# A change to a kernel

A Trainium2 kernel in raw Bass. Each change is traced through the code before it is run; then its result is given, and at the end why.

## The inputs

From the reference program:

~~~python
D_MODEL = 1024
BATCH = 1
SEQ = 256
DEPTH = 2
MEM_LEN = 256
EPS = 1e-6
N_BRANCH = 4
BRANCH_W = 256
CONV_W = 3
GLA_HEADS = 4
GLA_DK = 64
GLA_DV = 64
GLA_RANK = 16
GLA_TAU = 16.0
GLA_CHUNK = 64
S5_GROUP = 16
S5_GROUPS = BRANCH_W // S5_GROUP
S5_STATE = 64
S5_DT_MIN = 1e-3
S5_DT_MAX = 1e-1
DSA_HEADS = 4
DSA_HEAD_DIM = 64
IDX_HEADS = 8
IDX_DIM = 32
DSA_TOPK = 256
Q_BLOCK = 128
ROPE_THETA = 500000.0
ROPE_FRAC = 4
X_HEADS = 4
X_HEAD_DIM = 128
N_GROUPS = 4
EXPERTS_PER_GROUP = 4
N_EXPERTS = N_GROUPS * EXPERTS_PER_GROUP
TOPK_IN_GROUP = 2
D_FF_EXPERT = 512
IN_SPLITS = (
    BRANCH_W, BRANCH_W, BRANCH_W,
    GLA_HEADS * GLA_DK, GLA_HEADS * GLA_DK, GLA_HEADS * GLA_DV,
    GLA_HEADS * GLA_DV, GLA_RANK,
    BRANCH_W,
    DSA_HEADS * DSA_HEAD_DIM, DSA_HEAD_DIM, DSA_HEAD_DIM,
    IDX_HEADS * IDX_DIM, IDX_DIM, IDX_HEADS,
    N_BRANCH * D_MODEL,
)
D_IN = sum(IN_SPLITS)
kernel_name = 'hybrid_gated_conv_gla_s5_dsa_hmoe'
~~~

The reference program's inputs, by name, type and shape:

~~~text
x: float32 [1, 256, 1024]
mem: float32 [1, 256, 1024]
positions: int32 [1, 256]
norm_mix: float32 [2, 1024]
w_in: float32 [2, 1024, 6840]
conv_w: float32 [2, 3, 256]
conv_b: float32 [2, 256]
gla_a_up: float32 [2, 16, 256]
gla_a_b: float32 [2, 256]
gla_norm: float32 [2, 256]
s5_lambda_re: float32 [2, 16, 64]
s5_lambda_im: float32 [2, 16, 64]
s5_log_dt: float32 [2, 16]
s5_b_re: float32 [2, 16, 64, 16]
s5_b_im: float32 [2, 16, 64, 16]
s5_c_re: float32 [2, 16, 16, 64]
s5_c_im: float32 [2, 16, 16, 64]
s5_d: float32 [2, 256]
s5_w_glu: float32 [2, 256, 256]
s5_b_glu: float32 [2, 256]
w_branch: float32 [2, 4, 256, 1024]
w_out: float32 [2, 1024, 1024]
norm_cross: float32 [2, 1024]
w_cq: float32 [2, 1024, 512]
w_ckv: float32 [2, 1024, 1024]
w_co: float32 [2, 512, 1024]
norm_ffn: float32 [2, 1024]
w_route_group: float32 [2, 1024, 4]
b_route_group: float32 [2, 4]
w_route_expert: float32 [2, 1024, 16]
b_route_expert: float32 [2, 16]
w_e_gate: float32 [2, 16, 1024, 512]
w_e_up: float32 [2, 16, 1024, 512]
w_e_down: float32 [2, 16, 512, 1024]
norm_mem: float32 [1024]
norm_final: float32 [1024]
~~~

## The kernel

This version passes the check below. Parts that the changes do not touch are left out, as marked.

~~~python
from contextlib import ExitStack
import numpy as np
import concourse.bass as bass
from concourse import mybir
# ... lines 5 to 10 stand in the diff
D = 1024
S = 256
TB = S // P
KD = D // P
L = 2
EPS = 1e-6
W = 256
PI = float(np.pi)
# ... lines 19 to 21 left out
NS = 3
SLOT = KD * 512
N_EXP = 16
# ... lines 25 to 28 left out
         "g4", "g5", "g6", "g7", "br23", "wo0", "wo1", "cq", "co"]
MIX_COLS = {"m5": (D_K, GATES), "m3": (S_U, D_K), "m1": (C_C, G_K), "m2": (G_K, G_R),
            "m4": (G_R, S_U), "m0": (C_H, C_C)}
# ... lines 32 to 38 stand in the diff
    params=1, sp_in=1, sp_out=1, sp2_in=1, sp2_out=1, bt_mm=1, ct_mm=1, bc_ev=2, b2_ready=1,
    u_mm=1, st_ready=1, dl_mm=3, dl_ev=3, mx=2, ex=2, p_ready=1, pt_mm=3, pt_ev=3,
    o_mm=2, o_sq=2, o_ms=1, o_rt=1, o_done=1, sr=1, od_mm=1, od_ev=1, ybt_mm=1, ybt_ev=1,
    e_in=1, e_tab=1, bu_mm=8, bu_ev=8, zin=8, z_out=8, xs=8, yk=8, s5y=1, gelu=1, glu_mm=1, glu_ev=1, yc=1,
# ... lines 43 to 50 stand in the diff
    with ExitStack() as ctx:
        def sb(name, shape, dt=F32):
            return ctx.enter_context(nc.sbuf_tensor(name, shape, dt))
        sems = {}
        def sem(name):
            if name not in sems:
                sems[name] = ctx.enter_context(nc.semaphore(name))
            return sems[name]
        bank = [ctx.enter_context(nc.psum_tensor(f"bank{i}", [P, 512], F32)) for i in range(8)]
        ring = sb("ring", [P, NS, SLOT])
        x = sb("x", [P, TB, D])
# ... lines 62 to 74 stand in the diff
        mc_j = sb("mc_j", [P, 1], I32)
        pos_i = sb("pos_i", [P, TB], I32)
        pos_f = sb("pos_f", [P, TB])
# ... lines 78 to 83 left out
        g_fm = sb("g_fm", [P, 4, KD])
# ... lines 85 to 91 left out
        s5_c = sb("s5_c", [P, 2, 2, 64])
        s5_d = sb("s5_d", [P, 2])
        b_glu = sb("b_glu", [P, 2])
# ... lines 95 to 100 stand in the diff
        ki4 = sb("ki4", [P, TB, 4, 32])
        rp = sb("rp", [P, 4, TB, 32])
        qTd = sb("qTd", [P, 2, S])
# ... lines 104 to 112 left out
        pT = sb("pT", [P, 3, 4, P])
# ... lines 114 to 136 left out
        E = sb("E", [P, 2, 8, S])
# ... lines 138 to 148 left out
        Ef = E[:].rearrange("p r t s -> p (r t s)")
        qTx = Ef[:, 0:1024].rearrange("p (h s) -> p h s", h=4)
        oTx = Ef[:, 1024:2048].rearrange("p (h s) -> p h s", h=4)
# ... lines 152 to 165 stand in the diff
                self.e, self.name, self.n, self.l, self.base = eng, name, 0, None, 0
                self.own = sem(name + "_steps")
            def link(self, ins):
                ins.then_inc(self.own, 1)
                self.n += 1
                self.e.wait_ge(self.own, self.base + self.n)
                if self.name in ("pool", "pe"):
                    self.settle()
            def enter(self, l, stride):
                self.l, self.before, self.stride = l, self.n, stride
                self.base, self.n = l * stride + self.n, 0
            def leave(self):
                assert self.n < self.stride, (self.name, self.n)
                self.e.sem_inc(self.own, self.stride - self.n)
                self.base, self.n, self.l = L * self.stride + self.before, 0, None
            def done(self, ins, name, times=1):
                ins.then_inc(sem(name), 1)
                produced[name] = produced.get(name, 0) + times
            def need(self, name, k):
                per = PER[name]
                l = self.l if self.l is not None else L
# ... lines 187 to 206 stand in the diff
                return ap.rearrange("o (p k) n -> p (o k) n", p=P)
            one = bass.ds(l, 1)
            if name in MIX_COLS:
                a, b = MIX_COLS[name]
                return k_tiles(w_in[one, :, a:b]), KD, b - a
            if name[0] == "g":
                a = GATES + int(name[1:]) * 512
                return k_tiles(w_in[one, :, a:a + 512]), KD, 512
            if name.startswith("ckv"):
                a = int(name[3]) * 512
                return k_tiles(T["w_ckv"][one, :, a:a + 512]), KD, 512
            if name.startswith("br"):
                i = int(name[2])
                return T["w_branch"][one, i:i + 2].rearrange("o i (j p) n -> p (o i j) n", p=P), 4, D
            if name.startswith("wo"):
                a = int(name[2]) * 512
                return k_tiles(T["w_out"][one, :, a:a + 512]), KD, 512
            if name == "cq":
                return k_tiles(T["w_cq"][one]), KD, 512
            if name == "co":
                return T["w_co"][one].rearrange("o (h p) n -> p (o h) n", p=P), 4, D
        def slot(s, k, n):
            return ring[:, s, 0:k * n].rearrange("p (k n) -> p k n", n=n)
        block = ctx.enter_context(nc.Block())
        @block.sync
        def _(sp_):
            q = Order(sp_, "sp")
            sp_.dma_start(x[:], T["x"].rearrange("o (t p) n -> p (o t) n", p=P)).then_inc(sem("x_loaded"), 16)
# ... lines 235 to 249 stand in the diff
        @block.tensor
        def _(pe):
            q = Order(pe, "pe")
            mm = nc.tensor.matmul
            tr = nc.tensor.transpose
            def chunk(i):
                s = slot_of[i]
                pe.wait_ge(ld[s], q.l * (16 * loads[s]) + 16 * nth[i])
                return s
            def tokens_major(dst, src, w, nk):
                for k in range(nk):
                    ins = mm(dst, src(k), w(k), start=(k == 0), stop=(k == nk - 1))
                return ins
            def transposes(need_h):
                for t in range(TB):
# ... lines 265 to 267 left out
                    for j in range(4):
                        for k in (2 * j, 2 * j + 1):
                            for tb in range(TB):
# ... lines 271 to 277 stand in the diff
            for j in range(4):
                for k in (2 * j, 2 * j + 1):
                    for tb in range(TB):
                        ins = tr(bank[4 + j][:, (k % 2) * S + tb * P:(k % 2) * S + tb * P + P],
                                 h[:, tb, k::KD], ident[:])
                ins.then_inc(sem("m_tp_mm"), 1)
            pe.wait_ge(sem("m_tp_v"), 4)
            with pe.Fori(0, L) as l:
# ... lines 286 to 289 left out
                def feature_major(dst, s, n, c0, m=P, src=hT):
                    w = slot(s, KD, n)
                    for k in range(KD):
                        ins = mm(dst, w[:, k, c0:c0 + m], src[:, k, :], start=(k == 0), stop=(k == KD - 1))
# ... lines 294 to 302 left out
                pe.sem_inc(sem("used"), 1) if False else None
                mark = []
                def used(ins):
                    pass
                q.need("mix_mm", 2)
                q.done(pe, "used") if False else pe.sem_inc(sem("used"), 1)
# ... lines 309 to 316 left out
                pe.sem_inc(sem("used"), 1)
# ... lines 318 to 323 left out
                pe.sem_inc(sem("used"), 1)
# ... lines 325 to 332 left out
                pe.sem_inc(sem("used"), 1)
# ... lines 334 to 341 left out
                pe.sem_inc(sem("used"), 1)
# ... lines 343 to 349 left out
                pe.sem_inc(sem("used"), 1)
                def gates(g):
# ... lines 352 to 362 left out
                    pe.sem_inc(sem("used"), 1)
# ... lines 364 to 476 left out
                for u, b in ((0, 6), (1, 7), (2, 4)):
                    if b == 4:
                        q.need("o_done", 1)
                    for hd in range(4):
                        src = dl[:, 0, hd * P:hd * P + P] if u == 0 else \
# ... lines 482 to 496 left out
                def cross_keys():
# ... lines 498 to 504 left out
                    pe.sem_inc(sem("used"), 1)
                def cross_values():
# ... lines 507 to 511 left out
                    pe.sem_inc(sem("used"), 1)
# ... lines 513 to 546 left out
                def merge(i):
                    src = (yaT, ybT, ycT, ydT)[i]
# ... lines 549 to 563 left out
                    if i % 2:
                        q.need("mg_mm", i * 4 + 4)
                        pe.sem_inc(sem("used"), 1)
# ... lines 567 to 581 left out
                for nh in range(2):
# ... lines 583 to 591 left out
                    pe.sem_inc(sem("used"), 1)
# ... lines 593 to 601 left out
                pe.sem_inc(sem("used"), 1)
# ... lines 603 to 626 left out
                w = slot(s, 4, D)
                for tb in range(TB):
                    for nh in range(2):
                        for hd in range(4):
                            ins = mm(bank[tb * 2 + nh][:], oTx[:, hd, tb * P:tb * P + P],
                                     w[:, hd, nh * 512:nh * 512 + 512], start=(hd == 0), stop=(hd == 3))
                        q.done(ins, "cy_mm")
                q.need("cy_mm", 4)
                pe.sem_inc(sem("used"), 1)
# ... lines 636 to 638 left out
                for tb in range(TB):
                    for k in range(KD):
                        ins = mm(bank[0][:, tb * 20:tb * 20 + 20], hT[:, k, tb * P:tb * P + P], w_rt[:, k, :],
                                 start=(k == 0), stop=(k == KD - 1))
# ... lines 643 to 677 stand in the diff
            q = Order(act, "act")
            A = nc.scalar.activation
            def copy(dst, src, **kw):
                return A(dst, src, ACT.Copy, **kw)
            act.wait_ge(sem("mem_loaded"), 16)
            for tb in range(TB):
                A(kTx[:].rearrange("p a b -> p (a b)"), h[:, tb, :], ACT.Square,
# ... lines 685 to 687 left out
            A(st[:, 2, :], st[:, 1, :], ACT.Sqrt).then_inc(sem("m_root"), 1)
            act.wait_ge(sem("ang_ready"), 1)
            A(rope_cs[:, 1].rearrange("p t f -> p (t f)"), rr[:, 0, :], ACT.Sin).then_inc(sem("rope_ready"), 1)
            A(rope_cs[:, 0].rearrange("p t f -> p (t f)"), rr[:, 1, :], ACT.Sin).then_inc(sem("rope_ready"), 1)
# ... lines 692 to 708 left out
            with act.Fori(0, L) as l:
# ... lines 710 to 807 left out
                for b in range(2):
                    q.need("cq_mm", b + 1)
                    q.done(copy(qTx[:, 2 * b:2 * b + 2, :].rearrange("p a b -> p (a b)"), bank[b][:]), "cq_ev")
                q.need("cmx", 1)
                for tb in range(TB):
                    for hd in range(4):
                        ins = A(px[:, tb, hd, :], bank[4 + 2 * tb + hd // 2][:, (hd % 2) * S:(hd % 2) * S + S], ACT.Exp,
                                bias=cst[:, 0, tb, hd:hd + 1], scale=128 ** -0.5, accum_out=cst[:, 1, tb, hd:hd + 1])
                q.done(ins, "cex")
                for n in (1, 3):
                    q.need("cpt_mm", n + 1)
                    q.done(copy(pTx[:, n // 2, 2:4, :].rearrange("p a b -> p (a b)"), bank[n][:]), "cpt_a")
                for hp in range(2):
                    q.need("co_mm", hp + 1)
                    q.done(copy(oTx[:, 2 * hp:2 * hp + 2, :].rearrange("p a b -> p (a b)"), bank[4 + hp][:]), "co_ev")
                q.need("cy_ev", 4)
                norm_stats(2)
                norm_evacuate(3, 2)
# ... lines 826 to 837 stand in the diff
            act.wait_ge(sem("f_meansq"), 1)
            A(st[:, 2, :], st[:, 1, :], ACT.Sqrt).then_inc(sem("f_root"), 1)
        @block.gpsimd
        def _(pool):
            q = Order(pool, "pool")
            g = nc.gpsimd
            def load(dst, src, name):
                pool.dma_start(dst, src, allow_slow_non_contiguous=True).then_inc(sem(name), 16)
            load(h[:], T["mem"].rearrange("o (t p) n -> p (o t) n", p=P), "mem_loaded")
            load(pos_i[:], T["positions"].rearrange("o (t p) -> p (o t)", p=P), "pos_loaded")
            load(g_fm[:, 3, :], T["norm_mem"].rearrange("(p k) -> p k", p=P), "gm_loaded")
            q.link(g.memset(ident[:], 0.0))
# ... lines 850 to 855 stand in the diff
                                   base=-64, pattern=[[0, 64]], channel_multiplier=1))
            q.link(g.memset(cneg[:], 0.0))
            q.link(g.affine_select(out=cneg[:], in_=cneg[:], compare_op=ALU.is_ge, fill=NEG, base=0,
                                   pattern=[[-1, P]], channel_multiplier=1))
# ... lines 860 to 864 left out
            q.link(g.memset(mask_b[64:128, 1:2], 1.0))
            g.memset(junk[:], 0.0)
# ... lines 867 to 873 stand in the diff
                def par(dst, src):
                    load(dst, src, "par_loaded")
                par(g_fm[:, 0, :], fm(T["norm_mix"]))
                for i, n in enumerate(("s5_lambda_re", "s5_lambda_im")):
                    par(lam[:, i, :], T[n][one].rearrange("o (t g) s -> (g s) (o t)", g=2))
                for g2 in range(2):
                    par(lam[64 * g2:64 * g2 + 64, 2, :],
                        T["s5_log_dt"][one].rearrange("o (t g) -> g (o t)", g=2)[g2:g2 + 1].broadcast_to([64, 8]))
                for i, n in enumerate(("s5_b_re", "s5_b_im")):
                    par(s5_b[:, i], T[n][one].rearrange("o (t g) s c -> (g s) (o t) c", g=2))
                for i, n in enumerate(("s5_c_re", "s5_c_im")):
                    par(s5_c[:, i], T[n][one].rearrange("o (a g) c s -> (g c) (o a) s", a=2))
                par(g_fm[:, 1, :], fm(T["norm_cross"]))
                par(g_fm[:, 2, :], fm(T["norm_ffn"]))
                par(conv_w[:], T["conv_w"][one].rearrange("o k (j p) -> p (o k) j", p=P))
                par(conv_b[:], jp(T["conv_b"]))
# ... lines 890 to 939 left out
                for t in range(8):
# ... lines 941 to 943 left out
                    g.tensor_tensor(gel[:], zo, bc(E[:, 0:1, t, :], [P, 2, S]), ALU.mult)
                    q.link(g.tensor_tensor(ycT[:], zo, bc(E[:, 1:2, t, :], [P, 2, S]), ALU.mult))
                    q.link(g.tensor_tensor(xb[:, t % 2, 0, :], gel[:, 0, :], ycT[:, 1, :], ALU.subtract))
                    q.done(g.tensor_tensor(xb[:, t % 2, 1, :], gel[:, 1, :], ycT[:, 0, :], ALU.add), "xs")
                    q.need("xs", t + 1)
                for n in range(16):
                    i, tb, nh = n // 4, (n // 2) % 2, n % 2
                    q.need("mg_ev", n + 1)
                    src = gs[:, tb, i % 2, nh * 512:nh * 512 + 512]
                    dst_ = h[:, tb, nh * 512:nh * 512 + 512]
                    if i == 0:
                        q.done(g.tensor_copy(dst_, src), "mg_add")
# ... lines 956 to 963 stand in the diff
            q = Order(dve, "dve")
            v = nc.vector
# ... lines 966 to 974 stand in the diff
            for i in range(8):
                v.memset(invf[:, i:i + 1], float(inv[i]))
            dve.wait_ge(sem("pos_loaded"), 16)
            link(v.tensor_copy(pos_f[:], pos_i[:]))
            link(v.tensor_tensor(ang[:], bc(pos_f[:].unsqueeze(2), [P, TB, 8]),
                                 bc(invf[:].unsqueeze(1), [P, TB, 8]), ALU.mult))
            def reduce_angle(a, r_sin, r_cos, t0, t1):
                magic = 1.5 * 2.0 ** 23
                c1 = 6.28125
                c2 = float(np.float32(2 * np.pi - c1)) if False else 0.0019350051879882812
                c3 = float(2 * np.pi - c1 - c2)
                link(v.tensor_scalar(t0, a, 1.0 / (2 * PI), magic, ALU.mult, ALU.add))
                link(v.tensor_scalar(t0, t0, magic, None, ALU.subtract))
# ... lines 988 to 994 left out
            dve.sem_inc(sem("ang_ready"), 1)
# ... lines 996 to 1004 left out
            for j in range(4):
                dve.wait_ge(sem("m_tp_mm"), j + 1)
                v.tensor_tensor(memT[:, 2 * j:2 * j + 2, :], bank[4 + j][:].rearrange("p (k s) -> p k s", k=2),
                                bc(g_fm[:, 3, 2 * j:2 * j + 2].unsqueeze(2), [P, 2, S]), ALU.mult).then_inc(sem("m_tp_v"), 1)
# ... lines 1009 to 1038 left out
            with dve.Fori(0, L) as l:
# ... lines 1040 to 1042 left out
                s_ = lambda i: sp[:, i, :]
# ... lines 1044 to 1052 left out
                dve.sem_inc(sem("h_free"), 1)
# ... lines 1054 to 1096 left out
                dve.sem_inc(sem("ls_in"), 1)
# ... lines 1098 to 1106 left out
                for n in range(8):
# ... lines 1108 to 1111 left out
                    for i in range(2):
                        hd = n % 4 + 4 * i
                        src = rl[:, n % 2, i * wide:i * wide + wide]
# ... lines 1115 to 1195 left out
                for t in range(8):
# ... lines 1197 to 1200 left out
                    dve.sem_inc(sem("bu_ev"), 1)
# ... lines 1202 to 1216 left out
                for n in range(16):
                    i, tb, nh = n // 4, (n // 2) % 2, n % 2
# ... lines 1219 to 1225 left out
                for n in range(4):
                    nh, tb = n // 2, n % 2
                    q.need("wo_mm", n + 1)
                    xv = x[:, tb, nh * 512:nh * 512 + 512]
# ... lines 1230 to 1242 left out
                for n in (0, 2):
                    q.need("cpt_mm", n + 1)
                    ins = v.tensor_copy(pTx[:, n // 2, 0:2, :].rearrange("p a b -> p (a b)"), bank[n][:])
                    if n == 0:
                        ins.then_inc(sem("cpt_v"), 1)
                    else:
                        ins.then_inc(sem("cpt_v"), 1)
                q.need("cpt_v", 2)
                q.need("cpt_a", 2)
                dve.sem_inc(sem("cpt_ev"), 4)
                for n in range(4):
                    tb, nh = n // 2, n % 2
                    q.need("cy_mm", n + 1)
                    xv = x[:, tb, nh * 512:nh * 512 + 512]
                    q.done(v.tensor_tensor(xv, xv, bank[n][:], ALU.add), "cy_ev")
# ... lines 1258 to 1260 left out
                r_ = lambda i: rx[:, i]
                link(v.tensor_tensor(rt[:], bank[0][:, 0:40].rearrange("p (t n) -> p t n", t=2),
                                     bc(b_rt[:].unsqueeze(1), [P, TB, 20]), ALU.add))
                dve.sem_inc(sem("rt_e1"), 1)
# ... lines 1265 to 1274 left out
                for tb in range(TB):
                    link(v.tensor_tensor(rxx[:, tb], rt[:, tb, 4:20].rearrange("p (g e) -> p g e", g=4),
                                         bc(r_(5)[:, tb, :].unsqueeze(2), [P, 4, 4]), ALU.mult))
                link(v.tensor_tensor(rxx[:, :, 0:2, :], rxx[:, :, 0:2, :], rxx[:, :, 2:4, :], ALU.add))
                link(v.tensor_tensor(r_(8), rxx[:, :, 0, :], rxx[:, :, 1, :], ALU.add))
                first_max(r_(8), r_(0), r_(3), r_(4), r_(9))
                link(v.tensor_tensor(r_(6), r_(8), bc(r_(0)[:, :, 0:1], [P, TB, 4]), ALU.subtract))
                dve.sem_inc(sem("rt_x1"), 1)
                link(v.scalar_tensor_tensor(out=r_(8), in0=r_(9), scalar=NEG, in1=r_(8), op0=ALU.mult, op1=ALU.add))
                first_max(r_(8), r_(0), r_(3), r_(4), r_(10))
                q.need("rt_x2", 1)
                link(v.tensor_tensor(r_(9), r_(9), r_(10), ALU.add))
                link(v.tensor_tensor(r_(7), r_(7), r_(9), ALU.mult))
                link(v.tensor_reduce(r_(0)[:, :, 0], r_(7), AX, ALU.add))
                link(v.tensor_reduce(r_(0)[:, :, 1], r_(2), AX, ALU.add))
                link(v.tensor_tensor(r_(0)[:, :, 2], r_(0)[:, :, 0], r_(0)[:, :, 1], ALU.mult))
                link(v.reciprocal(r_(0)[:, :, 3], r_(0)[:, :, 2]))
                link(v.tensor_tensor(r_(7), r_(7), bc(r_(0)[:, :, 3:4], [P, TB, 4]), ALU.mult))
# ... lines 1293 to 1315 stand in the diff
            dve.wait_ge(sem("f_root"), 1)
            link(v.reciprocal(st[:, 3, :], st[:, 2, :]))
            dve.wait_ge(sem("go_loaded"), 16)
            for tb in range(TB):
                v.scalar_tensor_tensor(out=h[:, tb, :], in0=x[:, tb, :], scalar=st[:, 3, tb:tb + 1], in1=g_out,
                                       op0=ALU.mult, op1=ALU.mult).then_inc(sem("out_ready"), 1)
        for name, n in produced.items():
# ... lines 1323 to 1329 stand in the diff
        's5_w_glu', 's5_b_glu', 'w_branch', 'w_out', 'norm_cross', 'w_cq', 'w_ckv', 'w_co', 'norm_ffn',
        'w_route_group', 'b_route_group', 'w_route_expert', 'b_route_expert', 'w_e_gate', 'w_e_up',
        'w_e_down', 'norm_mem', 'norm_final']
def kernel(**inputs):
# ... lines 1334 to 1336 left out
    arrays, T = {}, {}
    for name in _INS:
        a = np.ascontiguousarray(inputs[name])
        arrays["in_" + name] = a
        T[name] = nc.dram_tensor("in_" + name, a.shape, mybir.dt.from_np(a.dtype), kind="ExternalInput").ap()
    out = nc.dram_tensor("out", (1, S, D), F32, kind="ExternalOutput").ap()
    trunk(nc, T, out)
    r = _run(nc, [arrays], core_ids=[0])
    return r.results[0]["out"]
~~~

## The check

Each version is built for the chip and then run in the instruction-level simulator with its race detector on. The run must end, and the outputs must be finite and agree with the reference within bounds. A version can fail by a data race, a semaphore race, a deadlock, NaN or inf, wrong values, a read of memory that it has not written, or a refusal by the build. The simulator fills memory that was never written with NaN and refuses most reads of bytes that still belong to an earlier tile.

## Change 1, to the kernel above

~~~diff
--- before.py
+++ after.py
@@ -5,6 +5,7 @@
 ALU = mybir.AluOpType
 ACT = mybir.ActivationFunctionType
 F32 = mybir.dt.float32
+F32R = mybir.dt.float32r
 I32 = mybir.dt.int32
 AX = mybir.AxisListType.X
 P = 128
@@ -32,7 +33,7 @@
 ND = len(DENSE)
 NCH = ND + 3 * N_EXP
 PER = dict(
-    used=NCH,
+    used=ND,
     sumsq=6, meansq=3, root=3, h_ready=6, tp_mm=16, tp_v=8, tp_a=8, hg_ready=2,
     mix_mm=12, mix_ev=12, rope=1, sa_mm=3, sa_ev=3, la_mm=1, la_ev=1, ix_mm=8, ix_ev=8, ix_acc=8,
     ls_in=1, ls_ab=1, ls_ex=1, gla_cum=1, gla_exp=1, gla_qk=1, ketok_mm=1, ketok_ev=1, att_mm=2, att_ev=2,
@@ -43,8 +44,14 @@
     u_conv=1, gate_mm=16, gate_ev=16, ckv_mm=4, ckv_ev=4, mg_mm=16, mg_ev=16, mg_add=16,
     wo_mm=4, wo_ev=4, cq_mm=2, cq_ev=2, cl_mm=4, cmx=1, cex=1, cp=1, cpt_mm=4, cpt_ev=4,
     co_mm=2, co_ev=2, cy_mm=4, cy_ev=4, rt_mm=1, rt_e1=1, rt_x1=1, comb=1,
-    gu_mm=64, gu_sg=64, gu_ev=64, dn_mm=64, dn_ev=64, layer_done=1, par_ld=0,
+    hs=1, flag=1, ffn_done=1,
 )
+PER_TURN = dict(split=3, w_hi=12, w_lo=12, w_used=12, pick=1, pickT_mm=1, pickT=1, ga_mm=2, ga_hi=2, ga_lo=2,
+                act_gate=1, hid=1, hidT_mm=1, hidT_hi=1, hidT_lo=1, y_mm=2, y_hi=2, y_lo=2,
+                sc_mm=4, x_acc=4)
+PASSES = 2
+RP = 6
+PIECE = SLOT // 4
 def bc(ap, shape):
     return ap.broadcast_to(shape)
 def trunk(nc, T, out):
@@ -62,13 +69,14 @@
         h = sb("h", [P, TB, D])
         hT = sb("hT", [P, KD, S])
         memT = sb("memT", [P, KD, S])
-        gs = sb("gs", [P, TB, 2, D])
-        kTx = sb("kTx", [P, 4, S])
-        vx = sb("vx", [P, TB, 512])
         ident = sb("ident", [P, P])
         gla_mask = sb("gla_mask", [P, P])
         cneg = sb("cneg", [P, P])
         scan_keep = sb("scan_keep", [P, S])
+        tri = sb("tri", [P, P])
+        ones = sb("ones", [P, P])
+        slot_no = sb("slot_no", [P, P])
+        flag = sb("flag", [P, 1], I32)
         mask_b = sb("mask_b", [P, 2])
         mask_c = sb("mask_c", [P, 2])
         mc_i = sb("mc_i", [P, 1], I32)
@@ -95,6 +103,12 @@
         w_glu = sb("w_glu", [P, 2, W])
         b_rt = sb("b_rt", [P, 20])
         w_rt = sb("w_rt", [P, KD, 20])
+        outer, branch_ctx = ctx, ExitStack()
+        def sb(name, shape, dt=F32):
+            return branch_ctx.enter_context(nc.sbuf_tensor(name, shape, dt))
+        gs = sb("gs", [P, TB, 2, D])
+        kTx = sb("kTx", [P, 4, S])
+        vx = sb("vx", [P, TB, 512])
         dt_ = sb("dtok", [P, TB, 424])
         dq = sb("dq", [P, TB, W])
         kk = sb("kk", [P, TB, 2, 64])
@@ -152,14 +166,32 @@
         px = Ef[:, 2048:4096].rearrange("p (t h m) -> p t h m", t=TB, h=4)
         pTx = gs[:].rearrange("p a b c -> p (a b c)")[:, 0:2048].rearrange("p (b h s) -> p b h s", b=2, h=4)
         cst = sb("cst", [P, 3, TB, 4])
-        sg = Ef[:, 0:1024].rearrange("p (t s) -> p t s", t=4)
-        heT = Ef[:, 1024:2048].rearrange("p (t s) -> p t s", t=4)
-        pf = pT[:].rearrange("p a b c -> p (a b c)")
-        rt = pf[:, 0:40].rearrange("p (t n) -> p t n", t=TB)
-        rx = pf[:, 40:136].rearrange("p (i t n) -> p i t n", i=12, t=TB)
-        rxx = pf[:, 136:168].rearrange("p (t g e) -> p t g e", t=TB, g=4)
-        comb = pf[:, 168:200].rearrange("p (t g e) -> p t g e", t=TB, g=4)
-        g_out = gs[:].rearrange("p a b c -> p (a b c)")[:, 0:D]
+        branch_ctx.close()
+        def sb(name, shape, dt=F32):
+            return outer.enter_context(nc.sbuf_tensor(name, shape, dt))
+        g_bc = sb("g_bc", [P, D])
+        hs_hi = sb("hs_hi", [P, TB, D], F32R)
+        hs_lo = sb("hs_lo", [P, TB, D], F32R)
+        ga_hi = sb("ga_hi", [P, KD, P], F32R)
+        ga_lo = sb("ga_lo", [P, KD, P], F32R)
+        pick = sb("pick", [P, TB, P], F32R)
+        pickT = sb("pickT", [P, S], F32R)
+        act_g = sb("act_g", [P, 512])
+        hid = sb("hid", [P, 512])
+        hidT_hi = sb("hidT_hi", [P, 4, P], F32R)
+        hidT_lo = sb("hidT_lo", [P, 4, P], F32R)
+        y_hi = sb("y_hi", [P, D], F32R)
+        y_lo = sb("y_lo", [P, D], F32R)
+        w_hi = sb("w_hi", [P, RP, PIECE], F32R)
+        w_lo = sb("w_lo", [P, RP, PIECE], F32R)
+        rt = sb("rt", [P, TB, 20])
+        rx = sb("rx", [P, 12, TB, 4])
+        rxx = sb("rxx", [P, TB, 4, 4])
+        comb = sb("comb", [P, TB, 4, 4])
+        sel = sb("sel", [P, TB, 4, 4])
+        place = sb("place", [P, TB, PASSES, N_EXP])
+        most = sb("most", [P, 2])
+        g_out = g_bc[:]
         produced = {}
         class Order:
             def __init__(self, eng, name):
@@ -187,20 +219,39 @@
                 self.e.wait_ge(sem(name), l * per + k)
                 if self.name == "pool" or self.name == "sp":
                     self.settle()
+            def need_turn(self, name, p, e, k):
+                per = PER_TURN[name]
+                self.e.wait_ge(sem(name), (self.l * PASSES + p) * (N_EXP * per) + e * per + k)
+            def turns(self, p, one):
+                one(p, 0, first=True)
+                self.settle()
+                with self.e.Fori(1, N_EXP - 1) as e:
+                    one(p, e)
+                one(p, N_EXP - 1, last=True)
+            def passes(self, one_pass, signals):
+                one_pass(0)
+                self.e.wait_ge(sem("flag"), self.l + 1)
+                self.settle()
+                more = self.e.value_load(flag[0:1, 0:1], min_val=0, max_val=1)
+                with self.e.If(more):
+                    one_pass(1)
+                with self.e.Else():
+                    for name, n in signals:
+                        if name in PER_TURN:
+                            credit = {"split": NS, "w_used": RP}.get(name, 0)
+                            self.e.wait_ge(sem(name), (self.l * PASSES + 1) * n + credit)
+                        else:
+                            self.e.wait_ge(sem("split"), (self.l * PASSES + 1) * (3 * N_EXP) + NS)
+                        self.e.sem_inc(sem(name), n)
             def settle(self):
                 self.e.sem_inc(sem("settled"), 1)
+        SC_BANKS = (7, 0, 1, 4)
         ld = [sem(f"loaded{s}") for s in range(NS)]
         slot_of = [i % NS for i in range(NCH)]
         e_slot = slot_of[ND:ND + 3]
-        loads = [slot_of.count(s) for s in range(NS)]
-        nth = [slot_of[:i].count(slot_of[i]) + 1 for i in range(NCH)]
-        last_in = {}
-        before = []
-        for i in range(2 * NCH):
-            s = slot_of[i % NCH]
-            if i >= NCH:
-                before.append(last_in[s] - NCH)
-            last_in[s] = i
+        dense_loads = [slot_of[:ND].count(s) for s in range(NS)]
+        loads = [n + PASSES * N_EXP for n in dense_loads]
+        nth = [slot_of[:i].count(slot_of[i]) + 1 for i in range(ND)]
         w_in = T["w_in"]
         def chunk_src(name, l):
             def k_tiles(ap):
@@ -235,15 +286,23 @@
             with sp_.Fori(0, L) as l:
                 q.l = l
                 for i, name in enumerate(DENSE):
-                    q.need("used", before[i] + 1 + NS)
+                    if i < NS:
+                        sp_.wait_ge(sem("split"), l * (PASSES * N_EXP * 3) + NS)
+                        q.settle()
+                    else:
+                        q.need("used", i - NS + 1)
                     src, k, n = chunk_src(name, l)
                     sp_.dma_start(slot(slot_of[i], k, n), src).then_inc(ld[slot_of[i]], 16)
-                with sp_.Fori(0, N_EXP) as e:
-                    for j, (wt, kk_, nn) in enumerate((("w_e_gate", KD, 512), ("w_e_up", KD, 512), ("w_e_down", 4, D))):
-                        sp_.wait_ge(sem("used"), l * NCH + e * 3 + (ND + j - NS + 1 + NS))
-                        q.settle()
-                        src = T[wt][bass.ds(l, 1), bass.ds(e, 1)].rearrange("o i (p k) n -> p (o i k) n", p=P)
-                        sp_.dma_start(slot(e_slot[j], kk_, nn), src).then_inc(ld[e_slot[j]], 16)
+                def experts(p):
+                    with sp_.Fori(0, N_EXP) as e:
+                        for j, (wt, k, n) in enumerate((("w_e_gate", KD, 512), ("w_e_up", KD, 512), ("w_e_down", 4, D))):
+                            if p == 0:
+                                q.need("used", ND + j - NS + 1)
+                            q.need_turn("split", p, e, j + 1)
+                            q.settle()
+                            src = T[wt][bass.ds(l, 1), bass.ds(e, 1)].rearrange("o i (p k) n -> p (o i k) n", p=P)
+                            sp_.dma_start(slot(e_slot[j], k, n), src).then_inc(ld[e_slot[j]], 16)
+                q.passes(experts, [(f"loaded{s}", 16 * N_EXP) for s in range(NS)])
             sp_.wait_ge(sem("out_ready"), 2)
             sp_.dma_start(out.rearrange("o (t p) n -> p (o t) n", p=P), h[:]).then_inc(sem("stored"), 16)
             sp_.wait_ge(sem("stored"), 16)
@@ -271,7 +330,6 @@
                                 ins = tr(bank[4 + j][:, (k % 2) * S + tb * P:(k % 2) * S + tb * P + P],
                                          h[:, tb, k::KD], ident[:])
                         q.done(ins, "tp_mm")
-            pe.sem_inc(sem("used"), NS)
             pe.wait_ge(sem("ident_ready"), 1)
             for tb in range(TB):
                 pe.wait_ge(sem("m_h_ready"), tb + 1)
@@ -643,35 +701,86 @@
                 q.done(ins, "rt_mm")
                 q.need("rt_e1", 1)
                 q.settle()
-                with pe.Fori(0, N_EXP) as e:
+                q.need("hs", 1)
+                sel_ = lambda tb: sel[:, tb].rearrange("p g e -> p (g e)")
+                mm(bank[0][:, 0:16], tri[:], sel_(0), start=True, stop=True)
+                mm(bank[0][:, 16:32], tri[:], sel_(1), start=True, stop=False)
+                mm(bank[0][:, 16:32], ones[:], sel_(0), start=False, stop=True)
+                mm(bank[0][:, 32:48], ones[:], sel_(0), start=True, stop=False)
+                q.done(mm(bank[0][:, 32:48], ones[:], sel_(1), start=False, stop=True), "rank_mm")
+                def split_products(dst, a_hi, a_lo, b_hi, b_lo, first, last):
+                    mm(dst, a_hi, b_hi, start=first, stop=False)
+                    mm(dst, a_hi, b_lo, start=False, stop=False)
+                    return mm(dst, a_lo, b_hi, start=False, stop=last)
+                def gather(p, e, banks_free):
+                    q.need_turn("pick", p, e, 1)
+                    if banks_free:
+                        q.need_turn("x_acc", p, e - 1, 0)
+                    for b in range(2):
+                        for k in range(4 * b, 4 * b + 4):
+                            for tb in range(TB):
+                                mm(bank[b][:, (k % 4) * P:(k % 4) * P + P], hs_hi[:, tb, k::KD], pick[:, tb, :],
+                                   start=(tb == 0), stop=False)
+                                ins = mm(bank[b][:, (k % 4) * P:(k % 4) * P + P], hs_lo[:, tb, k::KD], pick[:, tb, :],
+                                         start=False, stop=(tb == 1))
+                        ins.then_inc(sem("ga_mm"), 1)
+                def turn(p, e, first=False, last=False):
                     for j in range(2):
-                        pe.wait_ge(ld[e_slot[j]], l * (16 * loads[e_slot[j]]) + e * 16 + 16 * nth[ND + j])
-                        w = slot(e_slot[j], KD, 512)
-                        for ft in range(4):
-                            if j == 0:
-                                pe.wait_ge(sem("gu_ev"), l * 64 + e * 4 + ft + 1)
-                            for k in range(KD):
-                                ins = mm(bank[ft][:, j * S:j * S + S], w[:, k, ft::4], hT[:, k, :],
-                                         start=(k == 0), stop=(k == KD - 1))
-                            if j == 1:
-                                ins.then_inc(sem("gu_mm"), 1)
                         if j == 0:
-                            ins.then_inc(sem("used"), 1)
-                    pe.wait_ge(sem("gu_mm"), l * 64 + e * 4 + 4)
-                    pe.sem_inc(sem("used"), 1)
-                    pe.wait_ge(ld[e_slot[2]], l * (16 * loads[e_slot[2]]) + e * 16 + 16 * nth[ND + 2])
-                    w = slot(e_slot[2], 4, D)
-                    pe.wait_ge(sem("he_ready"), l * 64 + e * 4 + 4)
-                    for tb in range(TB):
+                            q.need_turn("ga_lo", p, e, 2)
+                        for i in range(4):
+                            n = 4 * j + i
+                            q.need_turn("w_lo", p, e, n + 1)
+                            for k in (2 * i, 2 * i + 1):
+                                c = slice((k % 2) * 512, (k % 2) * 512 + 512)
+                                ins = split_products(bank[2 + j][:], ga_hi[:, k, :], ga_lo[:, k, :], w_hi[:, n % RP, c],
+                                                     w_lo[:, n % RP, c], k == 0, k == KD - 1)
+                            ins.then_inc(sem("w_used"), 1)
+                        if j == 0:
+                            for tb in range(TB):
+                                ins = tr(bank[5][:, tb * P:tb * P + P], pick[:, tb, :].bitcast(F32), ident[:])
+                            ins.then_inc(sem("pickT_mm"), 1)
+                    if not last:
+                        gather(p, e + 1, not first)
+                    elif not first:
+                        q.need_turn("x_acc", p, e, 0)
+                    q.need_turn("hid", p, e, 1)
+                    for t in range(4):
+                        ins = tr(bank[4][:, t * P:t * P + P], hid[:, t::4], ident[:])
+                    ins.then_inc(sem("hidT_mm"), 1)
+                    q.need_turn("hidT_lo", p, e, 1)
+                    q.need_turn("pickT", p, e, 1)
+                    for t in range(4):
+                        n = 8 + t
+                        q.need_turn("w_lo", p, e, n + 1)
                         for nh in range(2):
-                            b = tb * 2 + nh
-                            pe.wait_ge(sem("dn_ev"), l * 64 + e * 4 + b + 1)
-                            for ft in range(4):
-                                ins = mm(bank[4 + b][:], heT[:, ft, tb * P:tb * P + P], w[:, ft, nh * 512:nh * 512 + 512],
-                                         start=(ft == 0), stop=(ft == 3))
-                            ins.then_inc(sem("dn_mm"), 1)
-                    pe.wait_ge(sem("dn_mm"), l * 64 + e * 4 + 4)
-                    pe.sem_inc(sem("used"), 1)
+                            c = slice(nh * 512, nh * 512 + 512)
+                            ins = split_products(bank[5 + nh][:], hidT_hi[:, t, :], hidT_lo[:, t, :], w_hi[:, n % RP, c],
+                                                 w_lo[:, n % RP, c], t == 0, t == 3)
+                            if t == 3 and nh == 0:
+                                ins.then_inc(sem("y_mm"), 1)
+                        if t < 3:
+                            ins.then_inc(sem("w_used"), 1)
+                    ins.then_inc(sem("y_mm"), 1)
+                    pe.wait_ge(sem("y_mm"), (l * PASSES + p) * (2 * N_EXP) + e * 2 + 2)
+                    pe.sem_inc(sem("w_used"), 1)
+                    for nh in range(2):
+                        c = slice(nh * 512, nh * 512 + 512)
+                        q.need_turn("y_lo", p, e, nh + 1)
+                        if nh == 0 and not last:
+                            q.need_turn("ga_lo", p, e + 1, 2)
+                        for tb in range(TB):
+                            b = SC_BANKS[nh * 2 + tb]
+                            mm(bank[b][:], pickT[:, tb * P:tb * P + P], y_hi[:, c], start=True, stop=False)
+                            mm(bank[b][:], pickT[:, tb * P:tb * P + P], y_lo[:, c], start=False,
+                               stop=True).then_inc(sem("sc_mm"), 1)
+                def one_pass(p):
+                    if p == 1:
+                        pe.wait_ge(sem("x_acc"), (l * PASSES + 1) * (4 * N_EXP))
+                    gather(p, 0, False)
+                    q.turns(p, turn)
+                q.passes(one_pass, [(n, N_EXP * PER_TURN[n]) for n in
+                                    ("ga_mm", "pickT_mm", "hidT_mm", "y_mm", "w_used", "sc_mm")])
                 q.leave()
         @block.scalar
         def _(act):
@@ -826,12 +935,45 @@
                 q.need("rt_x1", 1)
                 A(rx[:, 2].rearrange("p a b -> p (a b)"), rx[:, 1].rearrange("p a b -> p (a b)"), ACT.Exp)
                 q.done(A(rx[:, 7].rearrange("p a b -> p (a b)"), rx[:, 6].rearrange("p a b -> p (a b)"), ACT.Exp), "rt_x2")
-                with act.Fori(0, N_EXP) as e:
-                    for ft in range(4):
-                        act.wait_ge(sem("gu_mm"), l * 64 + e * 4 + ft + 1)
-                        act.wait_ge(sem("gu_ev"), l * 64 + e * 4 + ft + 1)
-                        A(sg[:, ft, :], bank[ft][:, 0:S], ACT.Silu).then_inc(sem("gu_sg"), 1)
-                act.wait_ge(sem("dn_ev"), l * 64 + 64 + 4)
+                q.need("hs_f", 2)
+                for tb in range(TB):
+                    q.done(copy(hs_hi[:, tb, :], h[:, tb, :]), "hs_h")
+                def pieces(p, e, js):
+                    for j in js:
+                        s_ = e_slot[j]
+                        act.wait_ge(ld[s_], l * (16 * loads[s_]) + 16 * (dense_loads[s_] + p * N_EXP + 1) + e * 16)
+                        for i in range(4):
+                            n = 4 * j + i
+                            q.need_turn("w_used", p, e, n + 1)
+                            copy(w_hi[:, n % RP, :], ring[:, s_, i * PIECE:i * PIECE + PIECE]).then_inc(sem("w_hi"), 1)
+                def gathered(p, e):
+                    for b in range(2):
+                        q.need_turn("ga_mm", p, e, b + 1)
+                        copy(ga_hi[:, 4 * b:4 * b + 4, :].rearrange("p a b -> p (a b)"),
+                             bank[b][:]).then_inc(sem("ga_hi"), 1)
+                def turn(p, e, first=False, last=False):
+                    pieces(p, e, (1,))
+                    q.need_turn("pickT_mm", p, e, 1)
+                    copy(pickT[:, :], bank[5][:, 0:S]).then_inc(sem("pickT"), 1)
+                    pieces(p, e, (2,))
+                    act.wait_ge(sem("w_used"), (l * PASSES + p) * (12 * N_EXP) + e * 12 + 8 + RP)
+                    A(act_g[:, :], bank[2][:], ACT.Silu).then_inc(sem("act_gate"), 1)
+                    if not last:
+                        gathered(p, e + 1)
+                    q.need_turn("hidT_mm", p, e, 1)
+                    copy(hidT_hi[:].rearrange("p a b -> p (a b)"), bank[4][:]).then_inc(sem("hidT_hi"), 1)
+                    if not last:
+                        pieces(p, e + 1, (0,))
+                    for nh in range(2):
+                        q.need_turn("y_mm", p, e, nh + 1)
+                        copy(y_hi[:, nh * 512:nh * 512 + 512], bank[5 + nh][:]).then_inc(sem("y_hi"), 1)
+                def one_pass(p):
+                    gathered(p, 0)
+                    pieces(p, 0, (0,))
+                    q.turns(p, turn)
+                q.passes(one_pass, [(n, N_EXP * PER_TURN[n]) for n in
+                                    ("w_hi", "ga_hi", "pickT", "act_gate", "hidT_hi", "y_hi")])
+                act.wait_ge(sem("x_acc"), l * (PASSES * N_EXP * 4) + PASSES * N_EXP * 4)
                 q.leave()
             for tb in range(TB):
                 A(h[:, tb, :], x[:, tb, :], ACT.Square, accum_out=st[:, 0, tb:tb + 1]).then_inc(sem("f_sumsq"), 1)
@@ -850,6 +992,11 @@
             g.affine_select(out=ident[:], in_=ident[:], compare_op=ALU.not_equal, fill=1.0, base=0,
                             pattern=[[-1, P]], channel_multiplier=1).then_inc(sem("ident_ready"), 1)
             q.link(g.memset(gla_mask[:], 1.0))
+            q.link(g.memset(ones[:], 1.0))
+            q.link(g.affine_select(out=tri[:], in_=ones[:], compare_op=ALU.is_ge, fill=0.0, base=0,
+                                   pattern=[[1, P]], channel_multiplier=-1))
+            q.link(g.iota(slot_no[:], pattern=[[1, P]], base=0, channel_multiplier=0,
+                          allow_small_or_imprecise_dtypes=True))
             q.link(g.affine_select(out=gla_mask[:], in_=gla_mask[:], compare_op=ALU.is_ge, fill=0.0, base=0,
                                    pattern=[[1, P]], channel_multiplier=-1))
             q.link(g.affine_select(out=gla_mask[:, 64:128], in_=gla_mask[:, 64:128], compare_op=ALU.is_ge, fill=0.0,
@@ -867,7 +1014,7 @@
             g.iota(mc_i[:], pattern=[[0, 1]], base=0, channel_multiplier=1).then_inc(sem("masks_ready"), 1)
             with pool.Fori(0, L) as l:
                 q.enter(l, 256)
-                pool.wait_ge(sem("layer_done"), l + 1)
+                q.need("ffn_done", 1)
                 one = bass.ds(l, 1)
                 fm = lambda t: t[one].rearrange("o (p k) -> p (o k)", p=P)
                 jp = lambda t: t[one].rearrange("o (j p) -> p (o j)", p=P)
@@ -956,8 +1103,10 @@
                     else:
                         q.need("mg_add", n - 3)
                         q.done(g.tensor_tensor(dst_, dst_, src, ALU.add), "mg_add")
+                q.need("cy_ev", 4)
+                load(g_bc[:], T["norm_ffn"][one].broadcast_to([P, D]), "g_loaded")
                 q.leave()
-            pool.wait_ge(sem("dn_ev"), 4 + 64 * L)
+            pool.wait_ge(sem("ffn_done"), L + 1)
             load(g_out, T["norm_final"].rearrange("(o n) -> o n", o=1).broadcast_to([P, D]), "go_loaded")
         @block.vector
         def _(dve):
@@ -966,9 +1115,9 @@
             flat = lambda t: t[:].rearrange("p a b -> p (a b)")
             flat3 = lambda t: t[:].rearrange("p a b c -> p (a b c)")
             link = q.link
-            dve.sem_inc(sem("layer_done"), 1)
-            dve.sem_inc(sem("gu_ev"), 4)
-            dve.sem_inc(sem("dn_ev"), 4)
+            dve.sem_inc(sem("ffn_done"), 1)
+            dve.sem_inc(sem("split"), NS)
+            dve.sem_inc(sem("w_used"), RP)
             dve.wait_ge(sem("m_sumsq"), 2)
             v.tensor_scalar(st[:, 1, :], st[:, 0, :], 1.0 / D, EPS, ALU.mult, ALU.add).then_inc(sem("m_meansq"), 1)
             inv = (500000.0 ** (-np.arange(8) * 0.125)).astype(np.float32)
@@ -1293,23 +1442,87 @@
                 for tb in range(TB):
                     link(v.tensor_tensor(comb[:, tb], bc(r_(5)[:, tb, :].unsqueeze(2), [P, 4, 4]),
                                          bc(r_(7)[:, tb, :].unsqueeze(1), [P, 4, 4]), ALU.mult))
-                q.settle()
                 combf = comb[:].rearrange("p t g e -> p t (g e)")
-                with dve.Fori(0, N_EXP) as e:
-                    for ft in range(4):
-                        dve.wait_ge(sem("gu_sg"), l * 64 + e * 4 + ft + 1)
-                        v.tensor_tensor(heT[:, ft, :], sg[:, ft, :], bank[ft][:, S:2 * S],
-                                        ALU.mult).then_inc(sem("he_ready"), 1)
-                    dve.wait_ge(sem("he_ready"), l * 64 + e * 4 + 4)
-                    dve.sem_inc(sem("gu_ev"), 4)
-                    for b in range(4):
-                        tb, nh = b // 2, b % 2
-                        dve.wait_ge(sem("dn_mm"), l * 64 + e * 4 + b + 1)
+                for tb in range(TB):
+                    ins = v.tensor_tensor(sel[:, tb], bc(r_(5)[:, tb, :].unsqueeze(2), [P, 4, 4]),
+                                          bc(r_(9)[:, tb, :].unsqueeze(1), [P, 4, 4]), ALU.mult)
+                q.done(ins, "hs")
+                dve.wait_ge(sem("g_loaded"), l * 16 + 16)
+                for tb in range(TB):
+                    q.done(v.tensor_tensor(h[:, tb, :], h[:, tb, :], g_bc[:], ALU.mult), "hs_f")
+                q.need("rank_mm", 1)
+                self_ = sel[:].rearrange("p t g e -> p t (g e)")
+                link(v.tensor_reduce(most[:, 0:1], bank[0][:, 32:48], AX, ALU.max))
+                v.tensor_scalar(flag[:], most[:, 0:1], float(P), None, ALU.is_gt).then_inc(sem("flag"), 1)
+                link(v.tensor_tensor(place[:, :, 0, :], bank[0][:, 0:32].rearrange("p (t n) -> p t n", t=2), self_, ALU.mult))
+                link(v.tensor_scalar(place[:, :, 0, :], place[:, :, 0, :], 1.0, None, ALU.subtract))
+                link(v.tensor_scalar(place[:, :, 1, :], place[:, :, 0, :], float(P), None, ALU.subtract))
+                for tb in range(TB):
+                    q.need("hs_h", tb + 1)
+                    ins = v.tensor_tensor(hs_lo[:, tb, :], h[:, tb, :], hs_hi[:, tb, :].bitcast(F32), ALU.subtract)
+                link(ins)
+                def choose(p, e):
+                    for tb in range(TB):
+                        at = place[:, tb, p, bass.ds(e, 1)] if not isinstance(e, int) else place[:, tb, p, e:e + 1]
+                        ins = v.tensor_scalar(pick[:, tb, :], slot_no[:], at, None, ALU.is_equal)
+                    ins.then_inc(sem("pick"), 1)
+                def pieces(p, e, js):
+                    for j in js:
+                        for i in range(4):
+                            n = 4 * j + i
+                            q.need_turn("w_hi", p, e, n + 1)
+                            v.tensor_tensor(w_lo[:, n % RP, :], ring[:, e_slot[j], i * PIECE:i * PIECE + PIECE],
+                                            w_hi[:, n % RP, :].bitcast(F32), ALU.subtract).then_inc(sem("w_lo"), 1)
+                        q.need_turn("w_lo", p, e, 4 * j + 4)
+                        dve.sem_inc(sem("split"), 1)
+                def gathered(p, e):
+                    for b in range(2):
+                        q.need_turn("ga_hi", p, e, b + 1)
+                        v.tensor_tensor(ga_lo[:, 4 * b:4 * b + 4, :].rearrange("p a b -> p (a b)"), bank[b][:],
+                                        ga_hi[:, 4 * b:4 * b + 4, :].rearrange("p a b -> p (a b)").bitcast(F32),
+                                        ALU.subtract).then_inc(sem("ga_lo"), 1)
+                def accumulate(p, e):
+                    for n in range(4):
+                        nh, tb = n // 2, n % 2
+                        q.need_turn("sc_mm", p, e, n + 1)
                         xv = x[:, tb, nh * 512:nh * 512 + 512]
-                        v.scalar_tensor_tensor(out=xv, in0=bank[4 + b][:], scalar=combf[:, tb, bass.ds(e, 1)], in1=xv,
-                                               op0=ALU.mult, op1=ALU.add).then_inc(sem("dn_ev"), 1)
-                    dve.wait_ge(sem("dn_ev"), l * 64 + e * 4 + 8)
-                dve.sem_inc(sem("layer_done"), 1)
+                        w = combf[:, tb, bass.ds(e, 1)] if not isinstance(e, int) else combf[:, tb, e:e + 1]
+                        v.scalar_tensor_tensor(out=xv, in0=bank[SC_BANKS[n]][:], scalar=w, in1=xv,
+                                               op0=ALU.mult, op1=ALU.add).then_inc(sem("x_acc"), 1)
+                def turn(p, e, first=False, last=False):
+                    pieces(p, e, (1,))
+                    if not first:
+                        accumulate(p, e - 1)
+                    if not last:
+                        q.need_turn("pickT_mm", p, e, 1)
+                        choose(p, e + 1)
+                    pieces(p, e, (2,))
+                    q.need_turn("act_gate", p, e, 1)
+                    v.tensor_tensor(hid[:, :], act_g[:, :], bank[3][:], ALU.mult).then_inc(sem("hid"), 1)
+                    if not last:
+                        gathered(p, e + 1)
+                    q.need_turn("hidT_hi", p, e, 1)
+                    v.tensor_tensor(hidT_lo[:].rearrange("p a b -> p (a b)"), bank[4][:],
+                                    hidT_hi[:].rearrange("p a b -> p (a b)").bitcast(F32),
+                                    ALU.subtract).then_inc(sem("hidT_lo"), 1)
+                    if not last:
+                        pieces(p, e + 1, (0,))
+                    for nh in range(2):
+                        c = slice(nh * 512, nh * 512 + 512)
+                        q.need_turn("y_hi", p, e, nh + 1)
+                        v.tensor_tensor(y_lo[:, c], bank[5 + nh][:], y_hi[:, c].bitcast(F32),
+                                        ALU.subtract).then_inc(sem("y_lo"), 1)
+                    if last:
+                        accumulate(p, e)
+                def one_pass(p):
+                    choose(p, 0)
+                    gathered(p, 0)
+                    pieces(p, 0, (0,))
+                    q.turns(p, turn)
+                q.passes(one_pass, [(n, N_EXP * PER_TURN[n]) for n in
+                                    ("split", "w_lo", "pick", "ga_lo", "hid", "hidT_lo", "y_lo", "x_acc")])
+                dve.wait_ge(sem("x_acc"), l * (PASSES * N_EXP * 4) + PASSES * N_EXP * 4)
+                dve.sem_inc(sem("ffn_done"), 1)
                 q.leave()
             dve.wait_ge(sem("f_sumsq"), 2)
             v.tensor_scalar(st[:, 1, :], st[:, 0, :], 1.0 / D, EPS, ALU.mult, ALU.add).then_inc(sem("f_meansq"), 1)
@@ -1323,7 +1536,7 @@
             if name in PER and PER[name] != n and name not in ("used",):
                 print("semaphore", name, "produced", n, "said", PER[name])
 N_PAR = 23
-for _n, _k in dict(h_free=1, rt_x2=1, cpt_v=2, cpt_a=2, settled=0).items():
+for _n, _k in dict(rank_mm=1, hs_f=2, hs_h=2, h_free=1, rt_x2=1, cpt_v=2, cpt_a=2, settled=0).items():
     PER[_n] = _k
 _INS = ['x', 'mem', 'positions', 'norm_mix', 'w_in', 'conv_w', 'conv_b', 'gla_a_up', 'gla_a_b', 'gla_norm',
         's5_lambda_re', 's5_lambda_im', 's5_log_dt', 's5_b_re', 's5_b_im', 's5_c_re', 's5_c_im', 's5_d',
~~~

### Trace

1. Diff, in order.
 - Constants: `F32R`; `PER` loses the old expert counters, gains `hs`, `flag`, `ffn_done`, and `used=ND`; `PER_TURN`, `PASSES=2`, `RP=6`, `PIECE=1024` floats.
 - SBUF: `tri`, `ones`, `slot_no`, `flag`; `gs`, `kTx`, `vx` move into `branch_ctx`, closed before the expert buffers are allocated.
 - `Order`: `need_turn`, `turns`, `passes`; banks `SC_BANKS = (7, 0, 1, 4)`; new `loads`.
 - SP: dense loads wait on `split` or `used`; expert loads run per pass.
 - PE: rank matmuls (bank 0), gather (0, 1), gate/up (2, 3), transposes (5, 4), down (5, 6), scatter (7, 0, 1, 4).
 - ACT: high parts and Silu. Pool: constants, `g_bc` load, `ffn_done`. DVE: selection, ranks, low parts, accumulation into `x`.

2. Shared memory. After `branch_ctx.close()` the new tiles can lie over branch tiles. In allocation order, `g_bc` covers bytes 0-4 KiB of the branch part (first of `gs`, also `pTx`), `hs_hi` 4-12, `hs_lo` 12-20 (rest of `gs`, then `kTx`), `ga_hi` 20-24 (`vx`). Can the `g_bc` DMA hit a live `pTx`? It follows `q.need("cy_ev", 4)`; the `cy_mm` matmuls read `oTx`, made from the attention product, so the `pTx` readers are done. `hs_hi` is written only after `hs_f`, later than `rt_mm`.

3. Next layer over the expert tiles: ACT and DVE both wait `x_acc` at `l*128+128`, Pool waits `ffn_done`. The last accumulate, which reads `comb`, follows the last scatter, which makes or follows every other read of the expert tiles. No live byte is overwritten by printed code. Whether some tile in the unprinted allocations is initialised once and then needed in layer 1 is in omitted lines.

4. Space: the expert tiles add 4+8+8+4+4+1+1+2+2+2+2+4+4+24+24 = 94 KiB and about 2 KiB of small ones, replacing branch space rather than adding to it. The full total cannot be formed from the printed declarations.

5. Ranks. `tri` keeps 1 where j-p >= 0, so as stationary operand it yields an inclusive prefix count. Block 1 adds `ones` times `sel_(0)`; columns 32:48 hold totals. Does `start=True` on a second column group destroy the first? The Trainium skill says `first_mm` clears bits over the bank, not data; each earlier group is already finished. `place = rank*sel - 1` gives -1 for unselected tokens, which matches no `slot_no` in 0..127. Pass 1 subtracts 128. `flag` is 1 only if a total exceeds 128. `sel` is ordered to PE by `hs`, and `most` by `link`.

6. `hs` data. DVE multiplies `h` by `g_bc` in place. PE's transposes of `h` fed `hT`, whose `rt_mm` DVE has passed. ACT waits `hs_f` 2, writes `hs_hi`; DVE waits `hs_h`, writes `hs_lo`, links, then `choose` raises `pick`. The feature order `k::KD` is d = 8p+k, the same as the weights' `(p k)`.

7. `w_used`, six slots. The credit is 6. Piece n of expert e waits for 12e+n+1, so PE must have used 12e+n-5 pieces. At e=0 pieces 0..5 pass on credit, and n=6 needs one use: slot 0 freed. At e=1, n=0 needs 13, that is seven uses, freeing piece 6, which is slot 0. PE emits 8 + 3 + 1 = 12 per expert. DVE's read of `w_hi` precedes `w_lo`, which PE waits on, so both tiles are safe.

8. Weight slots. `split` starts at 3. SP for e, j waits 3e+j+1, meaning load j of e-1 was split; DVE raises it after `w_lo` 4j+4. In pass 0 SP also waits for `used` ND+j-2. ACT waits `loaded` at 16*(dense+16p+1)+16e. Only one DMA per slot counter is in flight, so the Trainium skill's warning on two sharing a semaphore does not bite.

9. A middle turn, e=7. PE: bank 2 after `ga_lo`(7); bank 5 transposes; bank 3; `gather(8)` after `pick`(8) and `x_acc` = 28; bank 4 after `hid`(7); banks 5, 6; scatter 7. DVE: pieces(7,1), accumulate 6, choose 8, pieces(7,2), hid 7, gathered 8, hidT_lo 7, pieces(8,0), y_lo 7.

10. Is there a cycle? DVE and ACT do pieces(8,0) before `y`(7). The last of these, n=3, needs ten uses in turn 7, pieces 0..9. PE issues pieces 8 and 9 after `hidT_lo` and `pickT`, both raised earlier, and before any `y_lo` wait. For pieces(7,1), n=5 needs all twelve of turn 6; the twelfth comes before scatter 6. n=7 needs two of turn 7, from bank 2. For pieces(7,2), n=11 needs six of turn 7, whose low parts exist already. `choose(8)` needs only `pickT_mm`(7). No cycle appears.

11. First and last turns. At e=0, `gather(1, False)` needs no `x_acc`: nothing was scattered in this pass, and pass 1 waits for all 64 beforehand. At e=15 PE waits `x_acc`(15,0) = 60 before bank 4; DVE accumulated 14 earlier in that turn, then accumulates 15.

12. Bank reuse. Bank 0: gather 8 waits accumulate 6; scatter 7 waits `ga_lo`(8,2). Bank 4: `hidT`(7) follows `x_acc` 28, and scatter to it follows `hidT_lo`. Bank 5: `pickT` is copied before `y`, and `y_lo` is waited before the next transposes. Banks 2 and 3: `w_lo`(8,1) follows `hid`(7) on DVE. ACT reads each bank before DVE by `ga_hi`, `hidT_hi`, `y_hi`; `act_gate` separates bank 2 from bank 3. With `y_mm` split, ACT reads bank 5 while PE ends bank 6. The skill's collision rule by bank and quadrant is met.

13. Same-engine hazard on `x`. The old loop waited on `dn_ev`; now no DVE wait on `x_acc` is printed between accumulates. Could accumulate 7 read stale `x` from 6? DVE waits `sc_mm`(7), raised by PE after `x_acc` 28. That closes it through PE. `hid`, `y_lo` and `pick` rewrites likewise follow the PE reads.

14. SBUF rewrites on ACT: `act_g`(8) waits eight uses of turn 8, after `hid`(7). `pickT`(8) waits transposes that follow scatter 7. `ga_hi`(8) waits `ga_mm`(8), after PE's up products of 7. All ordered.

15. The untaken pass. Each producer waits for its full pass-0 total, credits 6 or 3 included, and adds 192, 48, 16 and so on; SP adds 256 to each `loaded`. Totals then equal the next layer's bases: `split` 96+3, `loads[s]` dense+32. A pass-0 wait never exceeds its total, so the addition cannot satisfy one early. `flag` is rewritten in layer 1 only after new loads and PE work depend on each reader.

16. Operands. F32R tiles are written under that type and bitcast for DVE subtraction; both matmul operands are F32R; transposes use F32 with F32 `ident`. Each DVE instruction has at most one PSUM tensor input, as the Trainium skill requires. Pool touches no PSUM. Three products of the split leave a small error; gather and scatter with 0/1 keep high and low parts. Empty slots give zeros. `hid[:, t::4]` matches the down weights' `(p k)` with k=4.

17. Forecast: no printed line yields a race, cycle or wrong index. The riskiest access is the accumulation into `x` and bank reuse by `gather`, closed by `q.need_turn("x_acc", p, e - 1, 0)`. The remaining risk is omitted lines (once-written branch tiles, total space) and the builder's handling of F32R. The version is expected to pass.

Verdict before the run: it passes the check (chance of passing: 74 in 100).

### Result

The version passed the check.

## Why change 1 passed

A near version failed with a semaphore race:

~~~text
SemaphoreRace: Activation (I-6232) waits for semaphore $101 loaded1 >= 368, which can be met by SP (I-269) (incremented it to 368) and also by SP (I-347) (incremented it to 624): on hardware the wait may pass after either.
~~~

From that version to this one:

~~~diff
--- before.py
+++ after.py
@@ -238,4 +238,9 @@
                 with self.e.Else():
                     for name, n in signals:
+                        if name in PER_TURN:
+                            credit = {"split": NS, "w_used": RP}.get(name, 0)
+                            self.e.wait_ge(sem(name), (self.l * PASSES + 1) * n + credit)
+                        else:
+                            self.e.wait_ge(sem("split"), (self.l * PASSES + 1) * (3 * N_EXP) + NS)
                         self.e.sem_inc(sem(name), n)
             def settle(self):
~~~

When the flag is 0, `passes` skips pass 1 and its `Else` adds the skipped counts. The weak place is `loaded{s}`. DMA completions raise it, while SP adds 256 to it as an instruction. The near version went straight to that `sem_inc`. Its message shows the result on `loaded1`: Activation waits for 368, which the increment to 368 and SP's increment to 624 (368 + 256) can both meet.

368 is 16 × 23, ACT's layer-0 wait at e = 15: `16 * (dense_loads[s_] + 1)` plus 15 × 16 gives seven dense loads. An early +256 could let ACT copy a slot before its last weights land.

This version first makes SP wait on `split` for `(l * PASSES + 1) * (3 * N_EXP) + NS`, 51 in layer 0. `split` starts at 3, so 51 needs all 48 DVE increments. Each follows `w_lo`, which follows `w_hi`, which ACT raises only after its `loaded` wait. So every pass-0 wait on the three counters has passed before SP adds.

For the `PER_TURN` names each producer waits for its own total before adding. The rule: an increment that a `wait_ge` did not count, and that could stand in for one that it counted, must be ordered after that wait or after the increments that it counted. Both kinds of wait are new in the same lines, and the message reports only `loaded1`; what the other counters would do without theirs was not run.

On a chip. No chip run of this version is shown, and a pass in the simulator leaves that open.

The trace in hindsight. Step 15 decided it, partly by a wrong reason. It says "Each producer waits for its full pass-0 total"; for `loaded` SP waits on `split`, 51 in layer 0. Its "so the addition cannot satisfy one early" omits the chain `loaded` wait, `w_hi`, `w_lo`, `split`.

Step 4, "about 2 KiB of small ones": the small tiles after `branch_ctx.close()` come to 1,192 bytes.

Step 16, "both matmul operands are F32R": the rank matmuls take `tri`, `ones` and `sel`, all F32.

Steps 3 and 4 rested on left-out declarations. Step 2's byte offsets assume allocation reuses the closed space in order. The pass settles space and the build's handling of F32R, and the branch tiles for the simulator only.

To carry over. Where a skipped pass is replaced by adding its counts, check for each counter that all earlier waits on it have passed, or that the increments they count have been made, before the addition, above all when DMA completions raise that counter and another instruction adds to it.
